# A change to a kernel

A Trainium2 kernel in raw Bass. Each change is traced through the code before it is run; then its result is given, and at the end why.

## The inputs

From the reference program:

~~~python
D_MODEL = 1024
BATCH = 1
SEQ = 256
DEPTH = 2
CHUNK = 64
N_MIXERS = 2
HEAD_SIZE = 64
N_HEADS = D_MODEL // HEAD_SIZE
D_FF = 4 * D_MODEL
CONV_WIDTH = 3
D_DECAY_LORA = 64
D_AAA_LORA = 64
D_MV_LORA = 32
D_GATE_LORA = 160
N_CONV_LAYERS = (DEPTH + 1) // 2
N_RWKV_LAYERS = DEPTH // 2
N_VRES = max(N_RWKV_LAYERS - 1, 0)
N_MOD = 6
NORM_EPS = 1e-6
GN_EPS = 64e-5
Q_BLOCK = 128
HEAD_DIM = 64
A_HEADS = D_MODEL // HEAD_DIM
A_KV_HEADS = 4
IDX_HEADS = 8
IDX_DIM = 64
TOPK_MAX = 256
B_HEADS = D_MODEL // HEAD_DIM
D_FF_2 = 4 * D_MODEL
ROPE_THETA = 10000.0
EPS = 1e-6
N_A = DEPTH // 2
N_B = DEPTH - N_A
A_Q = A_HEADS * HEAD_DIM
A_KV = A_KV_HEADS * HEAD_DIM
A_QI = IDX_HEADS * IDX_DIM
A_IN = A_Q + 2 * A_KV + A_QI + IDX_DIM + IDX_HEADS
A_SPLITS = [A_Q, A_Q + A_KV, A_Q + 2 * A_KV, A_Q + 2 * A_KV + A_QI, A_Q + 2 * A_KV + A_QI + IDX_DIM]
B_QK = B_HEADS * HEAD_DIM
B_KV_IN = 2 * B_QK + B_HEADS
_drawn_inputs = setup_inputs
def setup_inputs(seed=0):
    out = dict(first_inputs(seed))
    for name, value in second_inputs(seed + 1).items():
        if name != "x":
            out[name + "_2"] = value
    return out
def setup_inputs(seed=0):
    import zlib
    import numpy as np
    out = dict(_drawn_inputs(seed))
    spreads = {}
    factors = {'rw_w1': 6.603,
     'rw_w2': 5.769,
     'rw_a0': 2.797,
     'rw_a1': 3.127,
     'rw_a2': 2.884,
     'rw_ln_w': 2.964,
     'rw_ln_b': 4.306,
     'g_kv_2': 29.45,
     'g_attn_b_2': 28.976,
     'g_mlp_2': 4.816,
     'g_final_2': 30.468}
    for name, (base, spread) in spreads.items():
        noise = np.random.default_rng([zlib.crc32(name.encode()), seed]).standard_normal(out[name].shape)
        drawn = base * np.exp(spread * noise) if base else spread * noise
        out[name] = __import__('jax').numpy.asarray(drawn.astype(out[name].dtype))
    for name, factor in factors.items():
        out[name] = (out[name] * factor).astype(out[name].dtype)
    return out
~~~

## The kernel

This version passes the check below. Parts that the changes do not touch are left out, as marked.

~~~python
import itertools
from contextlib import ExitStack
import concourse.bass as bass
import numpy as np
from concourse import mybir
ALU = mybir.AluOpType
ACT = mybir.ActivationFunctionType
F32 = mybir.dt.float32
F32R = mybir.dt.float32r
AX_X = mybir.AxisListType.X
P = 128
SEQ = 256
# ... lines 13 to 17 left out
HD = 64
HEADS = D // HD
PAIRS = HEADS // 2
SLOTS = PAIRS // 2
CHUNK = 64
CHUNKS = SEQ // CHUNK
# ... lines 24 to 32 left out
NEG = -1e30
TAKEN = -3e38
# ... lines 35 to 52 left out
def constant_table():
# ... lines 54 to 81 left out
    tok = np.arange(QT)[None, :, None] * P + i[:, None, None]
# ... lines 83 to 86 left out
def build(nc, A, out):
    with ExitStack() as ctx:
        sems = {}
        def sem(name):
            if name not in sems:
                sems[name] = ctx.enter_context(nc.semaphore(name))
            return sems[name]
# ... lines 94 to 99 left out
        def at(name, shape, off, dt=F32):
            return nc.alloc_sbuf_tensor_at(name, shape, dt, offset=off)
        def new(name, shape, dt=F32):
            return at(name, shape, here(4 * int(np.prod(shape[1:]))), dt)
        FM = [P, KT, SEQ]
        FMB = 4 * KT * SEQ
# ... lines 106 to 121 left out
        r_off = [here(FMB) for _ in range(6)]
# ... lines 123 to 133 left out
        ss_all, ms_half, ss_log, root, root_sq, rms = (norm_st[:, 4 + 2 * i:6 + 2 * i] for i in range(6))
# ... lines 135 to 137 left out
        def c_(name):
            lo, hi = CONST_COLS[name]
            i = max(i for i in range(3) if CONST_AT[i] <= lo)
            return const[i][:, lo - CONST_AT[i]:hi - CONST_AT[i]]
        ident, mean_w, ones_w, head_ones, head_mean, rot_w = (c_(n) for n in ("ident", "mean", "ones", "head_ones", "head_mean", "rot"))
        level_t = c_("level_t").rearrange("p (j q) -> p j q", j=6)
        eye, eye_centered = c_("eye"), c_("eye_centered")
        admit, causal = c_("admit"), c_("causal")
        PACK = P + SEQ
# ... lines 147 to 171 left out
        RW = [at(f"rw{i}", FM, r_off[i]) for i in range(6)]
        rw_r, rw_k, rw_v, rw_c, rw_a, rw_kk = RW
# ... lines 174 to 189 left out
        PACKED = [P, 2, CHUNKS, CHUNK]
        DOUBLE = [P, 2, CHUNKS, 2 * CHUNK]
        next_at = [0, 0]
        def pair_new(name, shape, dt=F32):
# ... lines 194 to 202 left out
        v_tok, inv_t, bk_tok = [], [], []
# ... lines 204 to 207 left out
        nb_t, nk_t = ([pair_new(f"{n}{i}", DOUBLE) for i in range(2)] for n in ("nb_t", "nk_t"))
        ar = [scratch_new("ar0", DOUBLE)]
        b_fm, k_fm = (scratch_new(n, PACKED) for n in ("b_fm", "k_fm"))
        w_cum, w_inv = (scratch_new(n, [P, 2, SEQ]) for n in ("w_cum", "w_inv"))
        inv_x = scratch_new("inv_x", PACKED)
        ar.append(scratch_new("ar1", DOUBLE))
        n_m = [scratch_new(f"n_m{i}", PACKED) for i in range(2)]
        state = [scratch_new(f"state{i}", [P, 2, HD]) for i in range(2)]
        state_kept, wkv_rhs, wkv_u = (scratch_new(n, [P, 2, HD]) for n in ("state_kept", "wkv_rhs", "wkv_u"))
        w_end = scratch_new("w_end", [P, PAIRS, CHUNKS])
        t1 = at("t1", PACKED, rstd_off)
# ... lines 219 to 229 left out
        sel_bias = at("sel_bias", [P, PACK], r_off[3] + 6144)
        score = at("score", [P, PACK], r_off[4])
# ... lines 232 to 243 left out
        pair_logit = [at(f"pair_logit{i}", [P, 2, PACK], r_off[5] + 3072 * i) for i in range(2)]
        pair_probs = [at(f"pair_probs{i}", [P, 2, PACK], scr_off + 3072 * i) for i in range(2)]
        pair_turned = at("pair_turned", [P, 2, 3, P], scr_off + 8192)
# ... lines 247 to 253 stand in the diff
        stat_ps, misc = side_pair[:, 0, :, :], side_pair[:, 1, :, :]
        up_pair = (un_pair, side_pair)
# ... lines 256 to 270 stand in the diff
        def bank4(b):
            return b[:, :, :].rearrange("p a s -> p (a s)").rearrange("p (c q) -> p c q", c=CHUNKS)
# ... lines 273 to 290 left out
        BY_ROWS = ((0, 0), (1, 0), (0, 1), (1, 1))
# ... lines 292 to 305 left out
        U_RWO = add_wide(A["rw_w_o"][0], 0, BY_ROWS)
# ... lines 307 to 333 left out
        inv_t.append(at("inv_t2", PACKED, first_off + 2048))
        bk_tok.append(at("bk_tok2", [P, 2, 2, CHUNKS, CHUNK], first_off + 4096))
        ar.append(at("ar2", DOUBLE, third_ar_off))
        CROSSED = [P, CHUNKS, 2 * CHUNK]
# ... lines 338 to 343 stand in the diff
        def four_times(m, half):
            return m[:, half, 0:32].unsqueeze(2).to_broadcast([P, KT // 2, 4, 32])
        def four_of(m, half):
            return m[:, half, 0:P].rearrange("p t (r c) -> p t r c", r=4)
# ... lines 348 to 432 left out
        def ada_sums(s):
            return un[0] if s in (1, LAST_SET) else misc
# ... lines 435 to 449 stand in the diff
            return joined(m, j)[:, :, 0, :]
# ... lines 451 to 460 stand in the diff
                return acc[2], acc[3]
            return (acc[0], acc[1]) if p < (PAIRS_BESIDE if b else A_BESIDE) else (un[0], un[1])
        four_banks = (acc[3], acc[2], acc[3], un[0])
        def two_pairs(b, at_=0):
            return flat(b)[:, at_:at_ + P].rearrange("p (q s) -> p q s", q=2)
        def half_bank(b, at_):
            return flat(b)[:, 2 * P * at_:2 * P * (at_ + 1)].rearrange("p (c q) -> p c q", c=CHUNKS)
# ... lines 468 to 472 left out
        const_mid_in = sem("const_mid_in")
        @block.sync
        def _(sp):
# ... lines 476 to 503 left out
            for u in range(NU):
                if u == U_MLP[0] + 8:
                    sp.dma_start(const[1][:], A["const_table"][:, CONST_AT[1]:CONST_AT[2]]).then_inc(sem("const_mid_in"), 16)
# ... lines 507 to 524 left out
                if u == U_F:
                    sp.wait_ge(sem("x_ready"), x_done(N_MLP2))
                    sp.dma_start(b_f[:], A["b_f_2"].unsqueeze(0).to_broadcast([P // HEADS, HEADS])).then_inc(bf_loaded, 16)
# ... lines 528 to 546 left out
        lora1_scaled, lora1_done, lora1_out, lora1_turned, lora2_done, lora2_out = (
            sem(n) for n in ("lora1_scaled", "lora1_done", "lora1_out", "lora1_turned", "lora2_done", "lora2_out"))
# ... lines 549 to 556 stand in the diff
        kept_ready, eps_added = (sem(n) for n in ("kept_ready", "eps_added"))
        rk_ready, ycsq_ready, gn_var_done, gv_root, bonus_done, bonus_ready, bonus_shifted, bonus_gated, weighed, scaled, group_done, last_done = (
            sem(n) for n in ("rk_ready", "ycsq_ready", "gn_var_done", "gv_root", "bonus_done", "bonus_ready", "bonus_shifted",
# ... lines 560 to 569 left out
        def _(pool):
# ... lines 571 to 573 left out
            def link(ins):
                count[0] += 1
                ins.then_inc(chain, 1)
                pool.wait_ge(chain, count[0])
# ... lines 578 to 588 left out
            packed = lambda m: m.rearrange("p q c s -> p (q c) s")
            def build_bk(s):
# ... lines 591 to 596 stand in the diff
                G.tensor_tensor(k_fm[:].rearrange("p q c s -> p (q c s)"), rw_k[:, t, :].rearrange("p q s -> p (q s)"),
                                w_inv[:].rearrange("p q s -> p (q s)"), ALU.mult)
            def build_ar(s):
# ... lines 600 to 608 left out
                G.engine_nop().then_inc(built, 1)
            def gate_products(s):
                t = slice(2 * s, 2 * s + 2)
                spread = lambda vec: vecT[:, vec + 2 * s:vec + 2 * s + 2].unsqueeze(2).to_broadcast([P, 2, SEQ])
                link(G.tensor_tensor(rw_c[:, t, :], rw_r[:, t, :], rw_k[:, t, :], ALU.mult))
                G.tensor_tensor(rw_c[:, t, :], rw_c[:, t, :], spread(VEC_RK), ALU.mult).then_inc(rk_ready, 1)
                if s == 0:
                    pool.wait_ge(lora2_out, 20)
                G.tensor_tensor(rw_k[:, t, :], g_wkv[:, t, :], spread(VEC_LNW), ALU.mult).then_inc(sem("gate_weighed"), 1)
# ... lines 618 to 622 left out
            def group_gate(j):
                pool.wait_ge(bonus_shifted, j + 1)
                t = slice(*GN_GROUPS[j])
                G.tensor_tensor(rw_v[:, t, :], rw_v[:, t, :], g_wkv[:, t, :], ALU.mult).then_inc(bonus_gated, 1)
            def group_add(j):
                pool.wait_ge(scaled, j + 1)
                pool.wait_ge(bonus_gated, j + 1)
                t = slice(*GN_GROUPS[j])
                G.tensor_tensor(rw_k[:, t, :], rw_k[:, t, :], rw_v[:, t, :], ALU.add).then_inc(group_done, 1)
            pool.wait_ge(const_mid_in, 16)
            for s in range(SLOTS):
# ... lines 634 to 640 stand in the diff
                                        level_t[:, j, :].unsqueeze(1).to_broadcast([P, CHUNKS, CHUNK]), ALU.mult).then_inc(nm_ready, 1)
                    if j == (2 if s else 4) and s + 1 < SLOTS:
                        build_bk(s + 1)
                    if j == (3 if s else 5) and s + 1 < SLOTS:
# ... lines 645 to 654 stand in the diff
            group_add(2)
            group_weigh(3)
# ... lines 657 to 683 left out
        def _(act):
            A_ = nc.scalar.activation
            def split_half(u, s):
                if u >= NU:
                    return
                n = unit_cols(u)
                if s == 0:
                    act.wait_ge(landed[u % NSTAGE], 32 * (u // NSTAGE + 1))
                    if u >= 2:
                        act.wait_ge(unit_done, u - 1)
                half = W_HALF[s]
                if u == U_F:
                    A_(four_of(w_hi[u % 2], half), four_times(stage[u % NSTAGE], half), ACT.Copy).then_inc(hi_made, 1)
                    return
                A_(w_hi[u % 2][:, half, 0:n], stage[u % NSTAGE][:, half, 0:n], ACT.Copy).then_inc(hi_made, 1)
# ... lines 699 to 703 left out
            def link(ins):
                count[0] += 1
                ins.then_inc(chain, 1)
                act.wait_ge(chain, count[0])
# ... lines 708 to 710 left out
            def square(n, k):
# ... lines 712 to 721 left out
            def norm_root(n, a):
                act.wait_ge(ss_summed, QT * n + a + 1)
                A_(ss_log[:, a:a + 1], ss_all[:, a:a + 1], ACT.Ln, bias=eps_norm, scale=1.0 / D).then_inc(log_done, 1)
                act.wait_ge(log_done, QT * n + a + 1)
                A_(root[:, a:a + 1], ss_log[:, a:a + 1], ACT.Exp, scale=-0.5).then_inc(root_ready, 1)
            def scale_high(n, a):
                if n in TURNED:
                    act.wait_ge(rms_ready, QT * n + a + 1)
                    A_(x_piece(xs_of(n), a, 1), x_piece(x, a, 1), ACT.Copy, scale=rms[:, a:a + 1]).then_inc(xs_high_made, 1)
# ... lines 731 to 915 left out
            def lora1_outs():
                act.wait_ge(lora1_done, 1)
                A_(lora_tok[:, :, 0:RD], side_row[:, :, 0:RD], ACT.Tanh).then_inc(lora1_out, 1)
                A_(lora_tok[:, :, RD:P], side_row[:, :, RD:P], ACT.Copy).then_inc(lora1_out, 1)
                A_(lora_tok[:, :, P:2 * P], side_row[:, :, P:2 * P], ACT.Sigmoid).then_inc(lora1_out, 1)
                A_(lora_tok[:, :, 2 * P:3 * P].rearrange("p a (g c) -> p a g c", g=4),
                   side_row[:, :, 2 * P:P + RG].unsqueeze(2).to_broadcast([P, QT, 4, RG - P]), ACT.Sigmoid).then_inc(lora1_out, 1)
            def lora1_turned_out():
                act.wait_ge(lora1_turned, 1)
                A_(lora_h[:, 0:2, :], stat_ps[:, :, :], ACT.Copy).then_inc(lora1_out, 1)
                A_(lora_h[:, 2, :], misc[:, 0, :], ACT.Copy).then_inc(lora1_out, 1)
            def lora2_outs(half):
                for n in range(4):
                    t = 4 * half + n
                    if n % 2 == 0:
                        act.wait_ge(lora2_done, 2 * half + n // 2 + 1)
                    A_(rw_a[:, t, :], acc[n // 2][:, n % 2, :], ACT.Sigmoid, bias=vecT[:, VEC_A0 + t:VEC_A0 + t + 1]).then_inc(lora2_out, 1)
                    A_(rw_c[:, t, :], acc[2 + n // 2][:, n % 2, :], ACT.Sigmoid, bias=vecT[:, VEC_W0 + t:VEC_W0 + t + 1]).then_inc(lora2_out, 1)
            def inverse_norms(k):
# ... lines 935 to 941 left out
                for t in (2 * k, 2 * k + 1):
                    ka = vecT[:, VEC_KA + t:VEC_KA + t + 1]
                    A_(ka_mix[:, t, :], rw_a[:, t, :], ACT.Identity, scale=ka, bias=neg_ka[:, t:t + 1]).then_inc(ka_mixed, 1)
# ... lines 945 to 971 left out
            for k in range(4):
                act.wait_ge(lora2_done, 4 + k + 1)
                A_(g_wkv[:, 2 * k:2 * k + 2, :], acc[k][:], ACT.Copy).then_inc(lora2_out, 1)
# ... lines 975 to 978 left out
            A_(end_of[:, 0, :, :], chunk_ends[:, 0, :, :], ACT.Exp, scale=-DECAY).then_inc(chain_input, 1)
            for rows, to in zip(HEAD, HEAD[::-1]):
                A_(end_of[to, 1, :, :], chunk_ends[rows, 1, :, :], ACT.Exp, scale=-DECAY).then_inc(chain_input, 1)
            def cross_operands(s, half):
                if half == 0:
                    act.wait_ge(built, s + 1)
# ... lines 985 to 988 left out
                A_(ar_crossed[s][HEAD[1 - half]], ar[SLOT_AR[s]][HEAD[half], 1, :, :], ACT.Copy).then_inc(chain_input, 1)
            def value_evac(j, bank):
                act.wait_ge(unit_done, U_RWV + j + 1)
                act.wait_ge(sem("rw_ready"), 2)
# ... lines 993 to 1008 stand in the diff
                if j == UPD - 1:
# ... lines 1010 to 1012 left out
                act.wait_ge(y_done, CHUNKS * (SLOTS - 1 if j < 2 else SLOTS))
                A_(z_hi[:, 2 * j:2 * j + 2, :], rw_k[:, 2 * j:2 * j + 2, :], ACT.Copy).then_inc(z_hi_made, 1)
            def group_step(step, j):
# ... lines 1016 to 1028 left out
                else:
                    act.wait_ge(bonus_ready, j + 1)
                    for t in (2 * j, 2 * j + 1):
                        ins = A_(rw_v[:, t, :], rw_v[:, t, :], ACT.Identity, bias=vecT[:, VEC_LNB + t:VEC_LNB + t + 1])
# ... lines 1033 to 1049 stand in the diff
                        act.wait_ge(rhs_done, CHUNKS * s + j + 1)
                        A_(wkv_rhs[:], two_pairs(stat_ps), ACT.Copy).then_inc(rhs_out, 1)
                    elif step == "u":
# ... lines 1053 to 1058 left out
                        A_(wkv_u[:], two_pairs(stat_ps, P), ACT.Copy).then_inc(u_out, 1)
# ... lines 1060 to 1098 left out
            def four_high(b, j):
                act.wait_ge(pv_done, b + 2 * j + 2)
                A_(z_hi[:, 2 * j:2 * j + 2, :], four_banks[j][:], ACT.Copy).then_inc(z_hi_made, 1)
            def rope_load(u, v, r, n, scale=1.0):
# ... lines 1103 to 1105 left out
                A_(rope_in[r % 2][:, 0:n, :], un[v % 2][:, 0:n, :], ACT.Copy, scale=scale).then_inc(un_free, 1)
            rope_load(U_KI, V_A, ROPE_KI, 1)
            split(U_KI + 2)
            for j in range(2):
                rope_load(U_QI + j, V_A + 1 + j, ROPE_QI + j, 2)
                if j == 1:
                    act.wait_ge(rope_done, ROPE_KI + 1)
                    A_(ki_fm[HD:P, 0, :], ki_fm[0:HD, 0, :], ACT.Copy).then_inc(ki_copied, 1)
                split(U_QI + j + 2)
            rope_load(U_KA, V_A + 3, ROPE_K, 2)
            def score_relus(qt):
                act.wait_ge(score_done, qt + 1)
                for n in range(IDX_HEADS // 2):
# ... lines 1119 to 1121 left out
                    A_(score_r[n % 2][:, :, 0:KEYS[qt]], acc[n][:, :, 0:KEYS[qt]], ACT.Relu).then_inc(score_relu, 1)
# ... lines 1123 to 1220 left out
        def _(dve):
# ... lines 1222 to 1224 left out
            def link(ins):
                count[0] += 1
                ins.then_inc(chain, 1)
                dve.wait_ge(chain, count[0])
            def split_half(u, s):
                if u >= NU:
                    return
                n = unit_cols(u)
                dve.wait_ge(hi_made, 2 * u + s + 1)
                half = W_HALF[s]
                if u == U_F:
                    V.tensor_tensor(four_of(w_lo[u % 2], half), four_times(stage[u % NSTAGE], half), four_of(w_hi[u % 2], half).bitcast(F32),
                                    ALU.subtract).then_inc(lo_made, 1)
                    return
                V.tensor_tensor(w_lo[u % 2][:, half, 0:n], stage[u % NSTAGE][:, half, 0:n], w_hi[u % 2][:, half, 0:n].bitcast(F32),
                                ALU.subtract).then_inc(lo_made, 1)
# ... lines 1241 to 1558 left out
            def mixer_inputs(k, parts=range(3)):
                t = slice(2 * k, 2 * k + 2)
                if 0 in parts:
                    dve.wait_ge(ss_ready, k + 1)
                    dve.wait_ge(ss_root, k + 1)
                    link(V.tensor_tensor(tmp[:, t, :], tmp[:, t, :], ss_inv[:, t, :], ALU.mult))
                    link(V.scalar_tensor_tensor(out=tmp[:, t, :], in0=tmp[:, t, :], scalar=-3.0, in1=inverse_root[k], op0=ALU.add, op1=ALU.mult))
                if 1 in parts:
                    link(V.scalar_tensor_tensor(out=rw_kk[:, t, :], in0=rw_kk[:, t, :], scalar=0.5, in1=tmp[:, t, :], op0=ALU.mult, op1=ALU.mult))
                    dve.wait_ge(ka_mixed, 2 * k + 2)
                    V.scalar_tensor_tensor(out=rw_k[:, t, :], in0=ka_mix[:, t, :], scalar=1.0, in1=rw_k[:, t, :], op0=ALU.add, op1=ALU.mult)
                if 2 in parts:
                    V.scalar_tensor_tensor(out=rw_a[:, t, :], in0=rw_a[:, t, :], scalar=-1.0, in1=rw_kk[:, t, :], op0=ALU.mult, op1=ALU.mult)\
                        .then_inc(sem("rw_ready"), 1)
# ... lines 1573 to 1575 left out
            for j in range(8):
# ... lines 1577 to 1587 left out
                if j == 5:
                    dve.wait_ge(lora2_out, 16)
                    dve.wait_ge(const_mid_in, 16)
# ... lines 1591 to 1593 left out
                if j == 6:
                    for k in range(4):
                        dve.wait_ge(ss_done, k + 1)
                        V.tensor_scalar(tmp[:, 2 * k:2 * k + 2, :], acc[k][:], 1e-24, None, ALU.max).then_inc(ss_ready, 1)
# ... lines 1598 to 1606 left out
            V.tensor_tensor(first_ar[:, :, 1:CHUNK], nkk[:, :, 1:CHUNK], wc[:, :, 0:CHUNK - 1], ALU.mult)
            link(V.tensor_tensor(first_ar[:, :, CHUNK:2 * CHUNK], by_chunk(rw_r[:, 0:2, :]), wc, ALU.mult))
            V.engine_nop().then_inc(built, 1)
            mixer_inputs(1)
# ... lines 1611 to 1628 stand in the diff
                V.tensor_tensor(z_lo[:, t, :], rw_k[:, t, :], z_hi[:, t, :].bitcast(F32), ALU.subtract).then_inc(z_lo_made, 1)
            def group_step(step, j):
# ... lines 1631 to 1634 left out
                elif step == "bonus":
                    dve.wait_ge(bonus_done, j + 1)
                    V.tensor_tensor(rw_v[:, t, :], bonus_bank[:, :, :], rw_v[:, t, :], ALU.mult).then_inc(bonus_ready, 1)
                elif step == "add_eps":
                    dve.wait_ge(gv_root, j + 1)
                    V.scalar_tensor_tensor(out=s, in0=gn_bank[:, :, :], scalar=GN_EPS, in1=rw_r[:, t, :], op0=ALU.add, op1=ALU.mult).then_inc(eps_added, 1)
                elif step == "root":
                    dve.wait_ge(eps_added, j + 1)
# ... lines 1643 to 1646 left out
            def keep_y(s, c):
                dve.wait_ge(y_done, CHUNKS * s + c + 1)
                cols = slice(CHUNK * c, CHUNK * (c + 1))
                V.tensor_copy(y_wkv[:, 2 * s, cols], two_pairs(misc, P)[:, 0, :])
                for rows, to in zip(HEAD, HEAD[::-1]):
                    ins = V.tensor_copy(y_wkv[to, 2 * s + 1, cols], two_pairs(misc, P)[rows, 1, :])
# ... lines 1653 to 1670 stand in the diff
                        ins = V.tensor_tensor(x_, late(flat(acc[2 + q])[:, 2 * P:4 * P], j), x_, ALU.add)
                        if j < WKV_LEVELS[-1]:
                            link(ins)
                            ins = V.transpose(in_line(xn), in_line(xt))
                        ins.then_inc(inv_ready, 1)
# ... lines 1676 to 1704 left out
            V.tensor_tensor(rw_k[:, KT - 2:KT, :], rw_k[:, KT - 2:KT, :], rw_v[:, KT - 2:KT, :], ALU.add).then_inc(last_done, 1)
# ... lines 1706 to 1778 left out
            V.tensor_tensor(cos_root, c_("cos"), flat(acc[0])[:, 0:SEQ], ALU.mult).then_inc(tables_made, 1)
# ... lines 1780 to 1794 left out
            def rope_query(j):
# ... lines 1796 to 1803 stand in the diff
                if p + 1 < PAIRS:
                    pair_sums(0, p + 1)
# ... lines 1806 to 1832 left out
            V.tensor_tensor(f_z[:], un[V_B % 2][:, 0, :], root_row, ALU.mult).then_inc(un_free, 1)
# ... lines 1834 to 1882 left out
        def _(pe):
# ... lines 1884 to 1975 left out
            def turn_raw(n, tiles):
                half = 2 if tiles[0] == 0 else 4
# ... lines 1978 to 2147 left out
            for j in range(10):
# ... lines 2149 to 2157 left out
                if j == 6:
                    pe.wait_ge(lora2_out, 16)
                    pe.wait_ge(const_mid_in, 16)
# ... lines 2161 to 2175 left out
            pe.wait_ge(lora2_out, 20)
            pe.wait_ge(un_free, freed(V_RKV + 9))
# ... lines 2178 to 2189 stand in the diff
                        pe.wait_ge(tok_out, 4 * (j + 2) + 4)
                    pe.wait_ge(bonus_ready, j)
# ... lines 2192 to 2196 left out
                if j < 2:
                    pe.wait_ge(tok_out, 4 * (j + 2) + 3)
                if j:
                    pe.wait_ge(eps_added, j)
# ... lines 2201 to 2209 left out
            def by_head(out_, lhs, rhs, start=True, stop=True, cross=False):
                for rows, to in zip(HEAD, HEAD[::-1] if cross else HEAD):
                    ins = MM(out_[to], lhs[rows], rhs[rows], start=start, stop=stop, skip_group_check=True)
                return ins
            def last_of_y(i, c):
                for m in range(2):
                    ins = by_head(two_pairs(misc, P)[:, m, :], wkv_u[:, m, :], nb_t[i][:, m, c, CHUNK:2 * CHUNK], start=False)
                ins.then_inc(y_done, 1)
# ... lines 2218 to 2250 stand in the diff
                        for c in range(CHUNKS):
                            for m in range(2):
                                ins = by_head(half_bank(un[m], q)[:, c, :], (b_fm, k_fm)[q][:, m, c, :], eye, cross=m == 1)
# ... lines 2254 to 2282 stand in the diff
                            if c:
                                pe.wait_ge(state_ready, (CHUNKS - 1) * s + c)
                                if c == 1:
                                    pe.wait_ge(chain_input, 3 + 2 * s + 2)
# ... lines 2287 to 2289 left out
                            if c:
                                last_of_y(i, c - 1)
# ... lines 2292 to 2298 stand in the diff
                                pe.wait_ge(y_out, k)
                            if c < CHUNKS - 1:
# ... lines 2301 to 2333 left out
            def rot(r, n, v):
# ... lines 2335 to 2337 left out
                MM(misc[:, 0:n, :], rot_w, rope_in[r % 2][:, 0:n, :], start=True, stop=True).then_inc(rot_done, 1)
# ... lines 2339 to 2561 left out
~~~

## The check

Each version is built for the chip and then run in the instruction-level simulator with its race detector on. The run must end, and the outputs must be finite and agree with the reference within bounds. A version can fail by a data race, a semaphore race, a deadlock, NaN or inf, wrong values, a read of memory that it has not written, or a refusal by the build. The simulator fills memory that was never written with NaN and refuses most reads of bytes that still belong to an earlier tile.

## Change 1, to the kernel above

~~~diff
--- before.py
+++ after.py
@@ -247,7 +247,9 @@
         pair_stat = [at(f"pair_stat{i}", [P, 3, QT, 2], scr_off + 11264 + 64 * i) for i in range(2)]
         out_tok = at("out_tok", [P, QT, D], scr_off)
         assert top[0] <= nc.sbuf_usable_end, (top[0], nc.sbuf_usable_end)
-        acc = [ctx.enter_context(nc.psum_tensor(f"acc{i}", [P, 2, SEQ], F32)) for i in range(4)]
+        acc_first = ctx.enter_context(nc.psum_tensor("acc_first", [P, 2, 2, SEQ], F32))
+        acc = [acc_first[:, i, :, :] for i in range(2)] + [ctx.enter_context(nc.psum_tensor(f"acc{i}", [P, 2, SEQ], F32)) for i in (2, 3)]
+        gram_first = acc_first[:, :, :, :].rearrange("p m a s -> p m (a s)").rearrange("p m (c q) -> p m c q", c=CHUNKS)
         un_pair = ctx.enter_context(nc.psum_tensor("un", [P, 2, 2, SEQ], F32))
         side_pair = ctx.enter_context(nc.psum_tensor("side", [P, 2, 2, SEQ], F32))
         un = [un_pair[:, i, :, :] for i in range(2)]
@@ -256,15 +258,18 @@
         side_row = side_pair[:, :, :, :].rearrange("p i a s -> p i (a s)")
         GN_GROUPS = ((0, 2), (2, 4), (4, 6), (6, 8))
         gn_bank, bonus_bank = un[0], un[1]
-        GROUP_PE = {**{s: {10: ("bonus", s - 2), 16: ("var", s - 2)} for s in (2, 3)},
+        GROUP_PE = {**{s: {("t1", 3, 1): ("bonus", s - 2), ("dx", 3, 1): ("var", s - 2)} for s in (2, 3)},
                     4: {0: ("bonus", 2), 2: ("var", 2), 7: ("bonus", 3)}}
-        GROUP_ACT = {**{s: {10: (("square", s - 2),), 16: (("shift", s - 2),), 22: (("ln", s - 2), ("exp", s - 2), ("square_root", s - 2))} for s in (2, 3)},
+        GROUP_ACT = {**{s: {("t1", 2, 0): (("square", s - 2),), ("t1", 4, 0): (("shift", s - 2),),
+                            ("t1", 4, 1): (("ln", s - 2), ("exp", s - 2), ("square_root", s - 2))} for s in (2, 3)},
                      4: {0: (("square", 2),), 1: (("high", 0),), 2: (("high", 1),), 4: (("ln", 2),), 5: (("exp", 2), ("square_root", 2)), 7: (("shift", 2),),
                          10: (("shift", 3),)}}
-        GROUP_DVE = {**{s: {13: (("bonus", s - 2),), 27: (("add_eps", s - 2),), 30: (("root", s - 2),), 33: (("scale", s - 2),)} for s in (2, 3)},
+        GROUP_DVE = {**{s: {("dx", 3, 1): (("bonus", s - 2),), ("dx", 4, 1): (("add_eps", s - 2),), ("start", 0, 0) if s == 2 else ("t1", 5, 1): (("root", s - 2),),
+                            ("dx", 5, 1): (("scale", s - 2),)} for s in (2, 3)},
                      4: {2: (("low", 0),), 3: (("low", 1),), 4: (("bonus", 2),), 7: (("add_eps", 2),), 8: (("root", 2), ("scale", 2)), 9: (("bonus", 3),)}}
-        CROSSED_AT = ((15, 19), (29, 33))
-        SPLIT_BESIDE = {(0, 19): (0,), (0, 23): (1,), (1, 20): (0,), (2, 20): (1,)}
+        CROSSED_AT = ((("dx", 3, 1), ("dx", 4, 1)), (("dx", 4, 0), ("t1", 5, 1)))
+        SPLIT_HIGH = {(0, ("t1", 4, 1)): 0, (0, ("t1", 5, 1)): 1, (1, ("rhs", 2, 0)): 0, (2, ("rhs", 2, 0)): 1}
+        SPLIT_LOW = {(0, ("dx", 4, 1)): 0, (0, ("nb", 0, 0)): 1, (1, ("u", 2, 0)): 0, (2, ("u", 2, 0)): 1}
         ROWS_BETWEEN = {3: 1, 4: 1, 5: 2, 6: 1, 8: 2, 9: 1, 10: 1}
         def flat(b):
             return b[:, :, :].rearrange("p a s -> p (a s)")
@@ -338,6 +343,7 @@
         crossed_even = at("crossed0", CROSSED, third_ar_off + 4096)
         ar_crossed = [crossed_even, at("crossed1", CROSSED, third_ar_off + 6144), crossed_even, ar[1][:, 1, :, :]]
         SLOT_SET = (2, 0, 1, 0)
+        inv_of = [inv_t[2], inv_t[0], inv_t[1], at("inv_t3", PACKED, r_off[4] + 6 * 1024)]
         SLOT_AR = (0, 1, 2, 0)
         LAST = (U_CONV_OUT, U_MLP[0] + 28, U_RWO, U_MLP[1] + 28, U_OA, U_MLP[2] + 28, U_OB, U_MLP[3] + 28)
         W_HALF = (slice(0, KT // 2), slice(KT // 2, KT))
@@ -435,15 +441,16 @@
         def ada_turns(s):
             return un[0][:, 0, :] if s == LAST_SET else stat_ps[:, s % 2, :]
         WKV_LEVELS = range(1, 6)
-        wkv_prepare = [("gram", 0, 0), ("gram", 0, 1), ("tok", 0, 0), ("tok", 0, 1)]
-        for j in WKV_LEVELS:
+        wkv_prepare = [("vt", 0, 0), ("t1", 1, 0), ("t1", 1, 1), ("gk", 0, 0), ("dx", 1, 0), ("tok", 0, 0), ("dx", 1, 1),
+                       ("t1", 2, 0), ("tok", 0, 1), ("t1", 2, 1), ("dx", 2, 0), ("nk", 0, 0), ("dx", 2, 1)]
+        for j in (3, 4):
             wkv_prepare += [("t1", j, 0), ("t1", j, 1), ("dx", j, 0), ("dx", j, 1)]
-        WKV_CHAIN_AFTER = (0, 1, 1, 5, 6, 8, 11, 12, 14, 16, 18, 20)
+        LAST_LEVEL = [("t1", 5, 0), ("t1", 5, 1), ("dx", 5, 0), ("dx", 5, 1)]
+        NEXT_GRAM, NEXT_START, NEXT_NB = ("gb", 0, 0), ("start", 0, 0), ("nb", 0, 0)
+        LAST_STEPS = ([*LAST_LEVEL, NEXT_GRAM, NEXT_START, NEXT_NB],
+                      [NEXT_GRAM, *LAST_LEVEL[0:2], NEXT_START, *LAST_LEVEL[2:4], NEXT_NB])
+        WKV_CHAIN_AFTER = (0, 2, 3, 6, 8, 10, 12, 14, 16, 18, 20, 23)
         wkv_chain = [(step, c, 0) for c in range(CHUNKS) for step in ("rhs", "u", "sy")]
-        WKV_STEPS = []
-        for n, step in enumerate(wkv_prepare):
-            WKV_STEPS.append(step)
-            WKV_STEPS += [c for c, after in zip(wkv_chain, WKV_CHAIN_AFTER) if after == n]
         def joined(m, j):
             return m.rearrange("p (b two s) -> p b two s", two=2, s=1 << j)
         def early(m, j):
@@ -451,10 +458,19 @@
         def late(m, j):
             return joined(m, j)[:, :, 1, :]
         def wkv_steps(slot):
-            for step, j, q in WKV_STEPS:
-                chain_step = step in ("rhs", "u", "sy")
-                if 0 <= slot - chain_step < SLOTS:
-                    yield step, slot - chain_step, j, q
+            if slot == 0:
+                yield from ((step, 0, j, q) for step, j, q in (NEXT_GRAM, NEXT_START, NEXT_NB))
+            if slot == SLOTS:
+                yield from ((step, slot - 1, j, q) for step, j, q in wkv_chain)
+                return
+            for n, (step, j, q) in enumerate(wkv_prepare + LAST_STEPS[min(slot, 1)]):
+                of_next = step in ("gb", "start", "nb")
+                if slot + of_next < SLOTS:
+                    yield step, slot + of_next, j, q
+                if slot:
+                    yield from ((step, slot - 1, c, 0) for (step, c, _), after in zip(wkv_chain, WKV_CHAIN_AFTER) if after == n)
+        def step_key(slot, n, step, j, q):
+            return n if slot == SLOTS else (step, j, q)
         HEAD = (slice(0, HD), slice(HD, P))
         def pair_banks(b, p):
             if b == 0 and p == 1:
@@ -549,8 +565,9 @@
         xx_ready, mix_ready, mix_hi, mix_lo = (sem(n) for n in ("xx_ready", "mix_ready", "mix_hi", "mix_lo"))
         ka_mixed, kk0_ready, kksq_ready, ss_done, ss_ready, ss_root = (sem(n) for n in ("ka_mixed", "kk0_ready", "kksq_ready", "ss_done", "ss_ready", "ss_root"))
         cum_ready, exp_ready, built = (sem(n) for n in ("cum_ready", "exp_ready", "built"))
-        g_done, v_done, gk_done, tok_done, tok_out, inv_ready, lak_ready, chain_input = (
-            sem(n) for n in ("g_done", "v_done", "gk_done", "tok_done", "tok_out", "inv_ready", "lak_ready", "chain_input"))
+        g_done, v_done, gk_done, tok_done, tok_out, inv_ready, masked, chain_input = (
+            sem(n) for n in ("g_done", "v_done", "gk_done", "tok_done", "tok_out", "inv_ready", "masked", "chain_input"))
+        start_ready = sem("start_ready")
         nm_ready, t1_done, t1_out, dx_done = (sem(n) for n in ("nm_ready", "t1_done", "t1_out", "dx_done"))
         rhs_done, rhs_out, u_done, u_out, y_done, y_out, s_done, state_ready = (
             sem(n) for n in ("rhs_done", "rhs_out", "u_done", "u_out", "y_done", "y_out", "s_done", "state_ready"))
@@ -591,6 +608,7 @@
                 pool.wait_ge(sem("rw_ready"), s + 1)
                 pool.wait_ge(sem("exp_ready"), 2 * s + 2)
                 pool.wait_ge(tok_done, s)
+                pool.wait_ge(gk_done, s)
                 t = slice(2 * s, 2 * s + 2)
                 G.tensor_tensor(b_fm[:].rearrange("p q c s -> p (q c s)"), rw_a[:, t, :].rearrange("p q s -> p (q s)"),
                                 w_inv[:].rearrange("p q s -> p (q s)"), ALU.mult)
@@ -634,7 +652,7 @@
                 for j in WKV_LEVELS[1:]:
                     for q in range(2):
                         if j == 2:
-                            pool.wait_ge(inv_ready, 12 * s + q + 1)
+                            pool.wait_ge(masked, 2 * s + 1)
                         else:
                             pool.wait_ge(t1_done, 10 * s + 2 * (j - 3) + q + 1)
                         G.tensor_tensor(n_m[(j - 1) % 2][:, q, :, :], nb_t[s % 2][:, q, :, 0:CHUNK],
@@ -645,10 +663,12 @@
                         build_ar(s + 1)
                     if j == 4 and s >= 2:
                         group_weigh(s - 2)
+                    if j == 4 and s >= 3:
+                        group_add(s - 3)
+                gate_products(s)
                 if s >= 2:
                     group_gate(s - 2)
-                    group_add(s - 2)
-                gate_products(s)
+            group_add(1)
             group_weigh(2)
             group_gate(2)
             group_gate(3)
@@ -993,16 +1013,15 @@
                 A_(rw_v[:, 2 * j:2 * j + 2, :], bank[:], ACT.Copy).then_inc(un_free, 1)
             def beside_steps(slot, n):
                 if slot == 0:
-                    if n == 0:
+                    if n == ("vt", 0, 0):
                         inverse_norms(2)
-                    if n == 1:
                         split(U_RWV + 3)
                         inverse_norms(3)
                         value_evac(2, stat_ps)
-                    if n == 21:
+                    if n == ("t1", 5, 1):
                         value_evac(3, misc)
-                for half in SPLIT_BESIDE.get((slot, n + 2), ()):
-                    split_half(U_RWO + (slot > 0), half)
+                if (slot, n) in SPLIT_HIGH:
+                    split_half(U_RWO + (slot > 0), SPLIT_HIGH[slot, n])
                 if slot < SLOTS and n in CROSSED_AT[min(slot, 1)]:
                     cross_operands(slot, CROSSED_AT[min(slot, 1)].index(n))
             def rw_split(j):
@@ -1033,17 +1052,19 @@
                     ins.then_inc(bonus_shifted, 1)
             for slot in range(SLOTS + 1):
                 for n, (step, s, j, q) in enumerate(wkv_steps(slot)):
-                    if step == "gram":
+                    n = step_key(slot, n, step, j, q)
+                    if step == "vt":
                         act.wait_ge(v_done, s + 1)
                         act.wait_ge(lo_made, 2 * (BESIDE_SLOT[0] + 1))
-                        A_(v_tok[SLOT_SET[s]][:, q, :, :], half_bank(un[q], 1), ACT.Copy).then_inc(tok_out, 1)
+                        for m in range(2):
+                            A_(v_tok[SLOT_SET[s]][:, m, :, :], half_bank(un[m], 1), ACT.Copy).then_inc(tok_out, 1)
                     elif step == "tok":
                         if q == 1 and s + 1 < SLOTS:
                             wkv_build(s + 1)
                     elif step == "t1":
                         act.wait_ge(t1_done, 10 * s + 2 * (j - 1) + q + 1)
-                        A_(t1[:, q, :, :], half_bank(acc[q], 0), ACT.Copy).then_inc(t1_out, 1)
-                        if j == 1:
+                        A_(t1[:, q, :, :], half_bank(acc[2 + q], 0), ACT.Copy).then_inc(t1_out, 1)
+                        if j == 2:
                             act.wait_ge(tok_done, s + 1)
                             A_(bk_tok[SLOT_SET[s]][:, q, :, :, :].rearrange("p b c s -> p (b c s)"), flat(un[q]), ACT.Copy).then_inc(tok_out, 1)
                     elif step == "rhs":
@@ -1611,18 +1632,19 @@
             split(U_RWV + 2)
             dve.wait_ge(lo_made, 2 * (BESIDE_SLOT[0] + 1))
             def beside_steps(slot, n):
-                if slot == 0 and n == 3:
+                if slot == 0 and n == ("vt", 0, 0):
                     split(U_RWV + 3)
                     mixer_inputs(2)
                     dve.wait_ge(chain_input, 3)
-                if slot == 0 and n in (7, 11, 15):
-                    mixer_inputs(3, (n // 4 - 1,))
-                if slot == 0 and n == 23:
+                if slot == 0 and n in (("dx", 1, 1), ("dx", 2, 1), ("dx", 3, 1)):
+                    mixer_inputs(3, (n[1] - 1,))
+                if slot == 0 and n == ("dx", 5, 1):
                     dve.wait_ge(unit_done, U_RWV + 4)
-                for half in SPLIT_BESIDE.get((slot, n), ()):
-                    split_half(U_RWO + (slot > 0), half)
+                if (slot, n) in SPLIT_LOW:
+                    split_half(U_RWO + (slot > 0), SPLIT_LOW[slot, n])
             bc4 = lambda m, n: m.unsqueeze(1).to_broadcast([P, n, m.shape[-1]])
             in_line = lambda m: m.rearrange("p c s -> p (c s)")
+            in_pairs = lambda m: m.unsqueeze(1).unsqueeze(1).to_broadcast([P, 2, CHUNKS, m.shape[-1]])
             def rw_split(j):
                 dve.wait_ge(z_hi_made, Z_RW + j + 1)
                 t = slice(2 * j, 2 * j + 2)
@@ -1653,18 +1675,22 @@
                 ins.then_inc(y_out, 1)
             for slot in range(SLOTS + 1):
                 for n, (step, s, j, q) in enumerate(wkv_steps(slot)):
-                    xt, xn = inv_t[SLOT_SET[s]][:, q, :, :], inv_x[:, q, :, :]
-                    if step == "gram":
+                    n = step_key(slot, n, step, j, q)
+                    xt, xn = inv_of[s][:, q, :, :], inv_x[:, q, :, :]
+                    if step == "start":
                         dve.wait_ge(g_done, s + 1)
-                        raw_n = acc[q][:, :, :].rearrange("p a s -> p (a s)").rearrange("p (c q) -> p c q", c=CHUNKS)
-                        V.tensor_tensor(xt, raw_n[:, :, 0:CHUNK], bc4(level_t[:, 0, :], CHUNKS), ALU.mult)
-                        link(V.tensor_tensor(n_m[0][:, q, :, :], raw_n[:, :, 0:CHUNK], bc4(level_t[:, 1, :], CHUNKS), ALU.mult))
-                        V.tensor_tensor(xt, xt, bc4(eye, CHUNKS), ALU.add)
-                        link(V.tensor_tensor(nb_t[s % 2][:, q, :, :], raw_n, bc4(c_("masks"), CHUNKS), ALU.mult))
-                        V.transpose(in_line(xn), in_line(xt)).then_inc(inv_ready, 1)
-                    elif step == "tok":
+                        link(V.tensor_tensor(inv_of[s][:], gram_first[:, :, :, 0:CHUNK], in_pairs(level_t[:, 0, :]), ALU.mult))
+                        link(V.tensor_tensor(inv_of[s][:], inv_of[s][:], in_pairs(eye), ALU.add))
+                        for m in range(2):
+                            if s:
+                                dve.wait_ge(t1_done, 10 * s - 2 + m + 1)
+                            V.tensor_tensor(n_m[0][:, m, :, :], gram_first[:, m, :, 0:CHUNK], bc4(level_t[:, 1, :], CHUNKS), ALU.mult)
+                            V.transpose(in_line(inv_x[:, m, :, :]), in_line(inv_of[s][:, m, :, :])).then_inc(start_ready, 1)
+                    elif step == "nb":
+                        V.tensor_tensor(nb_t[s % 2][:], gram_first, in_pairs(c_("masks")), ALU.mult).then_inc(masked, 1)
+                    elif step == "nk":
                         dve.wait_ge(gk_done, s + 1)
-                        V.tensor_tensor(nk_t[s % 2][:, q, :, :], bank4(acc[2 + q]), bc4(c_("masks"), CHUNKS), ALU.mult).then_inc(lak_ready, 1)
+                        V.tensor_tensor(nk_t[s % 2][:], gram_first, in_pairs(c_("masks")), ALU.mult).then_inc(masked, 1)
                     elif step == "dx":
                         dve.wait_ge(dx_done, 10 * s + 2 * (j - 1) + q + 1)
                         x_ = late(in_line(xt), j)
@@ -1796,8 +1822,7 @@
                 rope(ROPE_Q + j, 2, q_fm[:, 2 * j:2 * j + 2, :], un[(V_A + 5 + j) % 2])
             rope_query(0)
             select(rounds - rounds // 2)
-            V.tensor_scalar(sel_bias[:], score[:], 0.5 * TAKEN, NEG, ALU.is_gt, ALU.mult).then_inc(sem("keys_chosen"), 1)
-            dve.wait_ge(sem("keys_chosen"), 1)
+            link(V.tensor_scalar(sel_bias[:], score[:], 0.5 * TAKEN, NEG, ALU.is_gt, ALU.mult))
             pair_logits(0, 0)
             rope_query(1)
             for p in range(PAIRS):
@@ -2178,12 +2203,12 @@
             def value_rows(j, bank, kts):
                 unit(U_RWV + j, bank, (h_hi, h_lo), kts=kts)
             def beside_steps(n):
-                if n == 1:
+                if n == ("vt", 0, 0):
                     value_rows(2, stat_ps, range(KT))
-                if n == 3:
+                if n == ("gk", 0, 0):
                     value_rows(3, misc, range(4))
-                if n in (7, 11, 15, 19):
-                    value_rows(3, misc, range(n // 4 + 3, n // 4 + 4))
+                if n[0] == "dx" and n[1] < WKV_LEVELS[-1] and n[2] == 1:
+                    value_rows(3, misc, range(n[1] + 3, n[1] + 4))
             def group_step(step, j):
                 if step == "bonus":
                     if j < 2:
@@ -2218,33 +2243,33 @@
             for slot in range(SLOTS + 1):
                 for n, (step, s, j, q) in enumerate(wkv_steps(slot)):
                     i, k_, r_ = s % 2, SLOT_SET[s], SLOT_AR[s]
-                    if step in ("gram", "tok", "t1", "dx"):
-                        xt, xn = inv_t[k_][:, q, :, :], inv_x[:, q, :, :]
-                    if step == "gram":
-                        if q == 0:
-                            pe.wait_ge(built, s + 1)
-                            pe.wait_ge(const_mid_in, 16)
-                            if s:
-                                pe.wait_ge(t1_out, 10 * s)
-                            pe.wait_ge(tok_out, 4 * s)
-                            if s == SLOTS - 1:
-                                pe.wait_ge(eps_added, s - 2)
-                                pe.wait_ge(bonus_ready, s - 2)
-                            for c in range(CHUNKS):
-                                for m in range(2):
-                                    ins = by_head(bank4(acc[m])[:, c, :], b_fm[:, m, c, :], ar[r_][:, m, c, :], cross=m == 1)
-                            ins.then_inc(g_done, 1)
-                            v = rw_v[:, 2 * s:2 * s + 2, :].rearrange("p m (c s) -> p m c s", c=CHUNKS)
-                            for c in range(CHUNKS):
-                                for m in range(2):
-                                    ins = by_head(half_bank(un[m], 1)[:, c, :], v[:, m, c, :], eye_centered, cross=m == 1)
-                            ins.then_inc(v_done, 1)
-                        else:
-                            pe.wait_ge(inv_ready, 12 * s)
-                            for c in range(CHUNKS):
-                                for m in range(2):
-                                    ins = by_head(bank4(acc[2 + m])[:, c, :], k_fm[:, m, c, :], ar[r_][:, m, c, :], cross=m == 1)
-                            ins.then_inc(gk_done, 1)
+                    n = step_key(slot, n, step, j, q)
+                    xt, xn = inv_of[s][:, q, :, :], inv_x[:, q, :, :]
+                    if step == "gb":
+                        pe.wait_ge(built, s + 1)
+                        pe.wait_ge(const_mid_in, 16)
+                        if s:
+                            pe.wait_ge(masked, 2 * s)
+                        for c in range(CHUNKS):
+                            for m in range(2):
+                                ins = by_head(gram_first[:, m, c, :], b_fm[:, m, c, :], ar[r_][:, m, c, :], cross=m == 1)
+                        ins.then_inc(g_done, 1)
+                    elif step == "vt":
+                        pe.wait_ge(tok_out, 4 * s)
+                        if s == SLOTS - 1:
+                            pe.wait_ge(eps_added, s - 2)
+                            pe.wait_ge(bonus_ready, s - 2)
+                        v = rw_v[:, 2 * s:2 * s + 2, :].rearrange("p m (c s) -> p m c s", c=CHUNKS)
+                        for c in range(CHUNKS):
+                            for m in range(2):
+                                ins = by_head(half_bank(un[m], 1)[:, c, :], v[:, m, c, :], eye_centered, cross=m == 1)
+                        ins.then_inc(v_done, 1)
+                    elif step == "gk":
+                        pe.wait_ge(masked, 2 * s + 1)
+                        for c in range(CHUNKS):
+                            for m in range(2):
+                                ins = by_head(gram_first[:, m, c, :], k_fm[:, m, c, :], ar[r_][:, m, c, :], cross=m == 1)
+                        ins.then_inc(gk_done, 1)
                     elif step == "tok":
                         if q == 0:
                             pe.wait_ge(tok_out, 4 * s + 2)
@@ -2254,29 +2279,31 @@
                         if q:
                             ins.then_inc(tok_done, 1)
                     elif step == "t1":
-                        pe.wait_ge(inv_ready, 12 * s + 2 * (j - 1) + q + 1)
-                        if j > 1:
+                        if j == 1:
+                            pe.wait_ge(start_ready, 2 * s + q + 1)
+                            if s:
+                                pe.wait_ge(inv_ready, 10 * s - 2 + q + 1)
+                        else:
+                            pe.wait_ge(inv_ready, 10 * s + 2 * (j - 2) + q + 1)
                             pe.wait_ge(nm_ready, 8 * s + 2 * (j - 2) + q + 1)
                         for c in range(CHUNKS):
-                            ins = by_head(half_bank(acc[q], 0)[:, c, :], n_m[(j - 1) % 2][:, q, c, :], xn[:, c, :])
+                            ins = by_head(half_bank(acc[2 + q], 0)[:, c, :], n_m[(j - 1) % 2][:, q, c, :], xn[:, c, :])
                         ins.then_inc(t1_done, 1)
                     elif step == "dx":
-                        if j == 1:
-                            pe.wait_ge(lak_ready, 2 * s + q + 1)
                         pe.wait_ge(t1_out, 10 * s + 2 * (j - 1) + q + 1)
                         for c in range(CHUNKS):
                             ins = by_head(late(half_bank(acc[2 + q], 1)[:, c, :], j), t1[:, q, c, :], late(xt[:, c, :], j))
                         ins.then_inc(dx_done, 1)
-                    else:
+                    elif step in ("rhs", "u", "sy"):
                         c, k = j, CHUNKS * s + j
                         before = state[(c - 1) % 2]
                         ar_of = (ar[r_][:, 0, c, :], ar_crossed[s][:, c, :])
                         rhs_, u_, s_, y_ = two_pairs(stat_ps), two_pairs(stat_ps, P), two_pairs(misc), two_pairs(misc, P)
                         if step == "rhs":
                             if c == 0:
-                                pe.wait_ge(inv_ready, 12 * s + 12)
+                                pe.wait_ge(inv_ready, 10 * s + 10)
                                 pe.wait_ge(tok_out, 4 * s + 4)
-                                pe.wait_ge(lak_ready, 2 * s + 2)
+                                pe.wait_ge(masked, 2 * s + 2)
                                 pe.wait_ge(un_free, freed(V_RKV + 11))
                             for m in range(2):
                                 ins = by_head(rhs_[:, m, :], nk_t[i][:, m, c, 0:CHUNK], v_tok[k_][:, m, c, :], start=(m == 0), stop=(c == 0))
@@ -2292,7 +2319,7 @@
                         elif step == "u":
                             pe.wait_ge(rhs_out, k + 1)
                             for m in range(2):
-                                ins = by_head(u_[:, m, :], inv_t[k_][:, m, c, :], wkv_rhs[:, m, :])
+                                ins = by_head(u_[:, m, :], inv_of[s][:, m, c, :], wkv_rhs[:, m, :])
                             ins.then_inc(u_done, 1)
                         else:
                             if k:
~~~

### Trace

1. Hunks in order.
 - PSUM: acc0/acc1 become one two-bank tensor `acc_first`, viewed as `gram_first` [P,2,4,128].
 - Tables `GROUP_*`, `CROSSED_AT`: integer keys become step tuples. `SPLIT_BESIDE` splits into `SPLIT_HIGH` and `SPLIT_LOW`.
 - `inv_of`: a per-slot inverse, with a new `inv_t3` at r_off[4]+6144.
 - Schedule: new steps gb, start, nb, vt, gk, nk. `wkv_steps` is rewritten, and `step_key` is new.
 - Semaphores: `masked` replaces `lak_ready`, and `start_ready` is new.
 - Pool: `build_bk` also waits `gk_done`, n_m at j=2 waits `masked`, and `group_add` and `gate_products` move.
 - Scalar: v_tok evacuation at vt, t1 read from acc[2+q], bk evacuation at j=2, beside keys.
 - Vector: start/nb/nk, beside keys. `sel_bias` uses `link` in place of `keys_chosen`.
 - PE: beside keys, gb/vt/gk, t1 into acc[2+q], new `inv_ready` numbers.

2. PSUM space and operands. acc_first takes 2 banks, acc2 and acc3 one each, un 2, side 2: 8 banks of 2 KiB. `in_pairs` gives [P,2,4,64] or [P,2,4,128], three free dims, matching the view. One Vector read spans two banks; the Trainium skill (Advanced Engine Details) says trn2 can read several PSUM banks with one instruction. Each op has only one tensor input from PSUM, as the PSUM page demands.

3. Can gb, start, nb, gk and nk collide in acc0/acc1? For slot s, nb raises `masked` to 2s+1 and nk raises it to 2s+2. gk waits `masked, 2 * s + 1`, and gb of the next slot waits 2(s+1). For s=0: gb free, nb→1, gk at 1, nk→2, gb(1) at 2. For s=3: nb→7, nk→8, and rhs waits 8. The start reads precede nb on the same queue. PE writes and Vector reads alternate.

4. acc2/acc3: t1 fills half 0, Scalar copies it (`t1_out`), dx fills half 1 after `t1_out`, Vector adds it (`inv_ready`). t1 at level j waits 10s+2(j-2)+q+1, which is dx (j-1,q). Level 1 with s=1 waits 9 and 10, which are dx 5 of slot 0. Every switch of engine on the bank has a wait.

5. inv_x and n_m[0]. `start` of s=1 waits t1_done 9+m, which is t1 (5,m) of slot 0, the last reader of both. For n_m[1], Pool waits masked 2s+1; nb(s) follows dx 5 of s-1 on Vector, and that follows t1 4. Closed. `inv_t3` covers 6144 to 8191 of r_off[4], the bytes of rw_a tiles 6 and 7. `build_bk(3)` reads them before built reaches 4, and start(3) waits g_done 4, behind `pe.wait_ge(built, s + 1)`.

6. nb(s+1) in slot s writes nb_t[(s+1)%2], the buffer that chain s-1 reads in this slot. The last chain step follows index 23; nb is index 27 (21 prepare steps, then gb, t1, t1, start, dx, dx, nb). `keep_y` waits y_done, but its call is left out, so whether that wait precedes nb on Vector is not visible. It stays a possible race only.

7. The un banks: vt fills half 1, `tok` q=0 waits tok_out 4s+2, and the bk copy at t1 2 waits tok_done. At t1 (2,0) Scalar waits for PE's index 8. Between them PE needs nothing later from Scalar, so there is no cycle. Group bonus in slots 2 and 3 comes at t1 (3,1), after tok_out 4s+4 can be met.

8. Do the new keys name exactly one place each? `step_key` returns `(step, j, q)` and drops s. In slot 0, `wkv_steps` first yields `(step, 0, j, q)` for gb, start and nb, then all of prepare and the last steps. The last of these is nb with s = 1. Written out for slot 0: gb0, start0, nb0, vt, t1(1,0), t1(1,1), gk, dx(1,0), …, t1(5,1), dx(5,0), dx(5,1), gb1, start1, nb1. Both nb0 and nb1 have the key ("nb",0,0).

9. Which tables hold that key? `SPLIT_LOW` has `(0, ("nb", 0, 0)): 1`. Vector's `beside_steps` tests `(slot, n) in SPLIT_LOW` with no look at s. It therefore matches at nb0, the third step, as well as at nb1. The call to `beside_steps` is left out of the print, but n is rebound at the top of the loop body, and passing s for slot would still give (0, key) at nb0.

10. What does the early call do? `split_half(U_RWO, 1)` begins `dve.wait_ge(hi_made, 2 * u + s + 1)`, that is 2·U_RWO+2. Who makes that value? Scalar's second half of U_RWO, by `SPLIT_HIGH` entry `(0, ("t1", 5, 1)): 1`. Before that, Scalar has split up to U_RWV+3 at vt and half 0 of U_RWO at t1 (4,1). Splits count two per unit in unit order, so even after half 0 the count is 2·U_RWO+1, one short.

11. Can Scalar reach t1 (5,1) with Vector held at nb0? Scalar there waits t1_done 10. PE does t1 (1,0) and (1,1) from start_ready, since start0 precedes nb0. t1 (2,0) waits `inv_ready, 10 * s + 2 * (j - 2) + q + 1` = 1. That increment comes from Vector's dx (1,0), queued after nb0. PE stops sooner if value_rows(3) needs the lo half of U_RWV+3, which Vector splits at vt, also behind nb0. So Vector waits for Scalar, Scalar for PE, and PE for Vector.

12. Do the other repeated keys matter? ("start",0,0) stands in `GROUP_DVE` only for slot 2, where start occurs once. gb is in no beside table. ("vt",0,0), ("gk",0,0) and the dx keys occur once per slot. Only the nb entry doubles.

13. The rest. Pool's `group_add(0)` in slot 3 waits scaled 1 from slot 2 and bonus_gated 1 from its own earlier gate, so it can run. `sel_bias` under `link` still waits for its own completion before `pair_logits`.

14. Weighing. The banks, counts and operands hold up; the nb_t reuse in step 6 is possible but unproved, and comes later in the run. The repeated key in slot 0 closes a three-engine cycle on every schedule, near the start of the recurrence. The remaining doubt is the unseen call of `beside_steps`. The forecast is a hang in slot 0, with Vector waiting on hi_made.

Verdict before the run: it deadlocks (chance of passing: 7 in 100).

### Result

The version deadlocked.

~~~text
DeadlockException: Deadlock detected!
simulate(): machine quiescent with 53 timeline(s) still parked — deadlock:
  core 0 I-1604: parked on SemWait { wait: SyncWait { sync_type: semaphore, id: 196, ant_name: Some("t1_done"), wait_mode: sem_ge_imm, wait_value: Some(3), wait_reg: None }, receive_overhead_ns: 8 }
  core 0 I-4068: parked on SemWait { wait: SyncWait { sync_type: semaphore, id: 110, ant_name: Some("hi_made"), wait_mode: sem_ge_imm, wait_value: Some(122), wait_reg: None }, receive_overhead_ns: 7 }
[cut]
~~~

## Trying a fix

Steps 8 to 11 found this. The Vector wait for `hi_made` 122 fits 2·U_RWO+2; `t1_done` 3 is t1 (2,0), awaited by Scalar or Pool. The message is cut. A repair must separate slot 0's opening steps; `step_key` does so for every table.

~~~diff
--- before.py
+++ after.py
@@ -471,5 +471,5 @@
                     yield from ((step, slot - 1, c, 0) for (step, c, _), after in zip(wkv_chain, WKV_CHAIN_AFTER) if after == n)
         def step_key(slot, n, step, j, q):
-            return n if slot == SLOTS else (step, j, q)
+            return n if slot == SLOTS else ("first_" + step if slot == 0 and n < 3 else step, j, q)
         HEAD = (slice(0, HD), slice(HD, P))
         def pair_banks(b, p):
~~~

Position n is below 3 in slot 0 only for gb0, start0 and nb0, so `SPLIT_LOW` now matches at nb1 alone, after Scalar's t1 (5,1) can raise `hi_made` to 122. The key stays a triple, so `n[0] == "dx"` still works. The nb_t reuse looks ordered: nb follows Vector's wait for dx (5,1), which PE issues after the chain's last step. Left-out calls and later slots, never yet run, keep some doubt. Chance of passing: 77 in 100.

The patched version passed the check.

The pass confirms that the doubled key was the fault, and the check found no second one behind it; the patched version was not run on a chip. The patch cures it: slot 0's three opening steps get keys of their own, no wait is added, and the low half stays at nb1. It gives up no part of the change, and no other printed table needs mending. The sentence before the patch that a repair must separate the opening steps is too strict: moving the `SPLIT_LOW` entry to a key that occurs once in slot 0 would also end the double match. That the last read of `nb_t` precedes nb rests on left-out lines.

## Why change 1 failed

The rule comes from the code: a table key without `s` fires at every step that carries it, and slot 0 runs gb, start and nb for two values of `s`. Before the change the key was the loop's position, different for each step of a slot. A chip is likely to hang as well (not run), since the waits are in the program, and the Trainium skill's hang page names unsatisfiable semaphore waits as a usual cause.

The trace in hindsight. The forecast before the run was right. Steps 8 to 11 decided it: the doubled key, the `SPLIT_LOW` entry, and the cycle of Vector, Scalar and PE.

Steps 9 and 6 leaned on left-out lines, the `beside_steps` and `keep_y` calls. The first is borne out by the patched version, which changes only the keys of slot 0's first three steps. Step 11's remark that PE may stop sooner, at value_rows(3), stays unproved.

Step 6's doubt can be narrowed: nb (index 27) follows Vector's wait for `dx` (5,1) (index 26), which PE issues after the chain step placed at index 23. Whether the last y product stands in that step is left out. The patched version has the same lines there and passed the simulator's race detector.

To carry over. When step numbers in a schedule become tuple keys, write out the whole step list of each kind of slot, the first and the last included, and check that each table key meant to act once occurs once there, especially for steps that a first slot yields both for itself and for the next one.
